# A change to a kernel

A Trainium2 kernel in raw Bass. Each change is traced through the code before it is run; then its result is given, and at the end why.

## The inputs

From the reference program:

~~~python
D_MODEL = 1024
BATCH = 1
SEQ = 256
DEPTH = 2
HEAD_DIM = 64
N_MIXERS = 2
DSW_GROUPS = ((128, 1), (512, 4), (2048, 16))
DSW_N_GROUPS = len(DSW_GROUPS)
DSW_HEADS_PER_GROUP = D_MODEL // (2 * HEAD_DIM)
DSW_HEADS = DSW_N_GROUPS * DSW_HEADS_PER_GROUP
DSW_OUT_WIDTH = DSW_HEADS_PER_GROUP * HEAD_DIM
MOBA_HEADS = D_MODEL // HEAD_DIM
MOBA_BLOCK = 256
MOBA_TOPK = 3
MOBA_Q_CHUNK = 32
D_FF = 4 * D_MODEL
REL_BUCKETS = 32
REL_MAX_DISTANCE = 2048
BIAS_HEADS = max(DSW_HEADS, MOBA_HEADS)
N_A_LAYERS = (DEPTH + 1) // 2
N_B_LAYERS = DEPTH // 2
EPS = 1e-6
NEG = -1e30
SCALE = HEAD_DIM ** -0.5
CTX_LEN = 256
GRID_W = 64
ROPE_THETA = 10000.0
QBLK = 128
A_HEADS = (D_MODEL // 2) // HEAD_DIM
A_KV_HEADS = A_HEADS // 4
A_WIDTH = A_HEADS * HEAD_DIM
B_WIDTH = D_MODEL - A_WIDTH
CONV_WIDTH = 31
AB_IN = A_WIDTH + 2 * A_KV_HEADS * HEAD_DIM + 2 * B_WIDTH
C_HEADS = (D_MODEL // 2) // HEAD_DIM
C_KV_HEADS = C_HEADS // 4
C_WIDTH = C_HEADS * HEAD_DIM
WINDOW = 128
def setup_inputs(seed=0):
    out = dict(first_inputs(seed))
    for name, value in second_inputs(seed + 1).items():
        if name != "x":
            out[name + "_2"] = value
    return out
def setup_inputs(seed=0):
    import zlib
    import numpy as np
    out = dict(_drawn_inputs(seed))
    spreads = {}
    factors = {'norm_mix': 4.647,
     'norm_ffn': 3.232,
     'a_q_gain': 8.0,
     'a_k_gain': 8.0,
     'b_q_gain': 8.0,
     'b_k_gain': 8.0,
     'ctx_2': 3.723,
     'mod_b_2': 2.802,
     'ln1_g_2': 8.0,
     'ln2_g_2': 5.759,
     'q_norm_a_2': 8.0,
     'k_norm_a_2': 8.0,
     'conv_b_2': 8.0,
     'conv_ln_g_2': 8.0,
     'conv_ln_b_2': 8.0,
     'q_norm_c_2': 8.0,
     'k_norm_c_2': 22.826,
     'sink_c_2': 8.0,
     'pool_scale_2': 8.0,
     'rt_grp_b_2': 8.0,
     'rt_exp_b_2': 8.0}
    for name, (base, spread) in spreads.items():
        noise = np.random.default_rng([zlib.crc32(name.encode()), seed]).standard_normal(out[name].shape)
        drawn = base * np.exp(spread * noise) if base else spread * noise
        out[name] = jnp.asarray(drawn.astype(out[name].dtype))
    for name, factor in factors.items():
        out[name] = (out[name] * factor).astype(out[name].dtype)
    return out
~~~

## The kernel

This version passes the check below. Parts that the changes do not touch are left out, as marked.

~~~python
from contextlib import ExitStack
import numpy as np
import concourse.bass as bass
from concourse import mybir
def Record(**fields):
    return type("Record", (), fields)
F32, I32, U32 = mybir.dt.float32, mybir.dt.int32, mybir.dt.uint32
ALU, ACT, AX = mybir.AluOpType, mybir.ActivationFunctionType, mybir.AxisListType.X
P = 128
D = 1024
KD = D // P
SEQ = CTX = 256
HD = 64
SCALE = HD ** -0.5
EPS = 1e-6
NEG = -1e30
BANK = 512
# ... lines 18 to 29 left out
EG, EPG = 4, 8
# ... lines 31 to 122 left out
    def tiles(self, n, trips=1):
# ... lines 124 to 133 left out
class Count:
    def __init__(self, eng, sem, start=0):
        self.eng, self.sem, self.n = eng, sem, start
# ... lines 137 to 139 left out
    def wait(self):
        self.eng.wait_ge(self.sem, self.n)
def build(nc, ins, out):
    ctx = ExitStack()
    with ctx:
# ... lines 145 to 163 left out
        hx = sb("hx", [P, 2, D])
        xn = sb("xn", [P, 2, D])
# ... lines 166 to 178 left out
        PS = ctx.enter_context(nc.psum_tensor("PS", [P, 8, BANK], F32))
# ... lines 180 to 182 left out
        ident = C("ident")
        def area(off, *shape):
            n = int(np.prod(shape))
            assert off + n <= ARENA, (off, n)
            a = arena[:, off:off + n]
            if len(shape) == 2:
                return a.rearrange("p (a b) -> p a b", a=shape[0])
            if len(shape) == 3:
                return a.rearrange("p (a b c) -> p a b c", a=shape[0], b=shape[1])
            return a
        XT = area(0, KD, SEQ + CTX)
# ... lines 194 to 202 left out
        tokens_d = dram("tokens_d", (SEQ + CTX, D))
        rows_d = dram("rows_d", (SEQ + CTX, 4, D))
        mod_d = dram("mod_d", (2, 2, 6 * D))
        R = Ring()
# ... lines 207 to 230 left out
        T_cd, T_cdo = R.tiles(3), R.tiles(2)
# ... lines 232 to 234 left out
        def use(tile, i=0):
            return i * tile.per + tile.first
        def tile_full(eng, tile, i=0):
            eng.wait_ge(full[tile.slot], (use(tile, i) + 1) * 16)
        def tile_used(eng, tile, i=0):
# ... lines 240 to 245 left out
        def norm_stage(src, dst, gain, shift, ready, bank=0, col=0, spare=None):
            s, b = shared("norm", squares=2, root=2, norm=2, turned=4, out_act=4, out_dve=4)
            return Record(src=src, dst=dst, gain=gain, shift=shift, ready=ready, s=s, b=b, bank=bank,
                           squares=[xn[:, t] if spare is None else spare for t in range(2)],
                           total=small[:, col:col + 2], root=small[:, col + 4:col + 6],
                           inverse=small[:, col + 6:col + 8],
                           turned=(s.turned, b.turned + 4),
                           done=[(s.out_act, b.out_act + 4), (s.out_dve, b.out_dve + 4)],
                           read=[(s.norm, b.norm + 2), (s.squares, b.squares + 2)])
        def raw_norm_stage(src, gain, added, order, banks, col, inverse_col):
            rooted = int(order is BY_TOKENS)
            s, b = shared("norm", squares=2, root=rooted, norm=rooted, turned=4, out_act=2, out_dve=2)
            return Record(src=src, gain=gain, added=added, order=order, banks=banks, s=s, b=b,
                          total=small[:, col:col + 2], eps2=small[:, col + 2:col + 4], root=small[:, col + 4:col + 6],
                          inverse=small[:, inverse_col:inverse_col + 2],
# ... lines 261 to 263 left out
        def own_steps(dve):
            return counts.setdefault("own", Count(dve, s_own))
        def at(eng, *events):
            for s, v in events:
                eng.wait_ge(s, v)
        def pe_norm(pe, n):
            for t in range(2):
                pe.wait_ge(n.s.norm, n.b.norm + t + 1)
                for k in range(KD):
                    col = (k % 2) * SEQ + t * P
                    mm = pe.transpose(PS[:, n.bank + k // 2, col:col + P], xn[:, t, k * P:(k + 1) * P], ident)
                    if t == 1 and k % 2:
                        mm.then_inc(n.s.turned, 1)
        def pe_raw_turn(pe, n, i):
# ... lines 278 to 282 left out
            mm.then_inc(n.s.turned, 1)
        def act_raw_out(act, n, i):
            t, h = n.order[i]
            act.wait_ge(n.s.turned, n.b.turned + i + 1)
# ... lines 287 to 289 left out
            out.then_inc(n.s.out_act, 1)
        def dve_raw_out(dve, n, i):
            t, h = n.order[i]
            dve.wait_ge(n.s.turned, n.b.turned + i + 1)
            dve.tensor_tensor(XL[:, 4 * h:4 * h + 4, t * P:(t + 1) * P],
                              PS[:, n.banks[i], :].rearrange("p (k t) -> p k t", k=4),
                              n.gain[:, 4 * h:4 * h + 4].unsqueeze(2).to_broadcast([P, 4, P]), ALU.mult)\
               .then_inc(n.s.out_dve, 1)
        def act_raw_square(act, n, t):
            for h in range(2):
                at(act, *n.added(t, h))
            act.activation(xn[:, t], n.src[:, t], ACT.Square, accum_out=n.total[:, t:t + 1]).then_inc(n.s.squares, 1)
        def act_raw_root(act, n):
            act.wait_ge(n.s.squares, n.b.squares + 2)
            root(act, n.root, n.total, D).then_inc(n.s.root, 1)
        def dve_raw_scales(dve, n):
            dve.wait_ge(n.s.root, n.b.root + 1)
            own = own_steps(dve)
            own(dve.tensor_scalar(n.eps2, n.total, EPS / D, EPS * EPS, ALU.mult, ALU.add))
            dve.reciprocal(n.inverse, n.root).then_inc(n.s.norm, 1)
            own.wait()
        def dve_raw_square_inverse(dve, n):
            dve.wait_ge(n.s.squares, n.b.squares + 2)
            own = own_steps(dve)
            own(dve.tensor_scalar(n.eps2, n.total, 1.0 / D, EPS, ALU.mult, ALU.add))
            own.wait()
            own(dve.reciprocal(n.inverse, n.eps2))
            own.wait()
        def pe_awake(pe, bank, n):
            for _ in range(n):
                pe.matmul(PS[:, bank, :], ones, const[:, 0:BANK], start=True, stop=True)
        def root(act, dst, total, n, eps=None):
# ... lines 322 to 324 left out
        def act_norm_sums(act, n, tiles=(0, 1)):
# ... lines 326 to 329 left out
        def act_norm_sum(act, n, t):
            act.activation(n.squares[t], n.src[:, t], ACT.Square, accum_out=n.total[:, t:t + 1])\
               .then_inc(n.s.squares, 1)
            act.wait_ge(n.s.squares, n.b.squares + t + 1)
            root(act, n.root[:, t:t + 1], n.total[:, t:t + 1], D).then_inc(n.s.root, 1)
        def act_norm(act, n, table_ready=()):
            act_norm_sums(act, n)
            at(act, *table_ready)
            norm_out(act, n, 0)
        def dve_norm_rows(dve, n):
            own = own_steps(dve)
            at(dve, *n.ready)
            for t in range(2):
                dve.wait_ge(n.s.root, n.b.root + t + 1)
                own(dve.reciprocal(n.inverse[:, t:t + 1], n.root[:, t:t + 1]))
                own.wait()
                dve.tensor_scalar(xn[:, t], n.src[:, t], n.inverse[:, t:t + 1], None, ALU.mult)\
                   .then_inc(n.s.norm, 1)
        def dve_norm(dve, n, between=None):
            dve_norm_rows(dve, n)
# ... lines 350 to 355 stand in the diff
                    eng.wait_ge(n.s.turned, n.b.turned + k // 2 + 1)
                src, dst = PS[:, n.bank + k // 2, (k % 2) * SEQ:(k % 2 + 1) * SEQ], n.dst[:, k, :]
                g, b = n.gain[:, k:k + 1], None if n.shift is None else n.shift[:, k:k + 1]
                if half == 0:
                    if b is None:
                        eng.activation(dst, src, ACT.Copy, scale=g).then_inc(n.s.out_act, 1)
                    else:
                        eng.activation(dst, src, ACT.Identity, scale=g, bias=b).then_inc(n.s.out_act, 1)
                elif b is None:
                    eng.tensor_scalar(dst, src, g, None, ALU.mult).then_inc(n.s.out_dve, 1)
                else:
                    eng.tensor_scalar(dst, src, g, b, ALU.mult, ALU.add).then_inc(n.s.out_dve, 1)
        def qkv_stage(src, units, normed, squares, rotated=None, hold=False, raw=None, halves=None):
            n = sum(bool(w.qk) for w in units)
            released = 0 if hold else len({id(w.tile) for w in units})
            s, b = shared("heads", product=len(units) - released, square=n, sum=n,
                          root=n, norm=n, turned=n, out=n, value=sum(w.v is not None for w in units))
# ... lines 373 to 395 left out
        def heads(n, dst, gain=None, rope=None, dup=1):
# ... lines 397 to 427 left out
        def quad_stage(raw, single, quads, dst_of, normed, squares, buffers, sums, mixed, t1, t2, halves=None):
# ... lines 429 to 440 left out
            s, b0 = shared("heads", product=first + 5 * n_q, square=n_qk, sum=n_qk, root=n_qk, norm=n_qk,
                           turned=n_qk, out=n_qk, value=n_v)
# ... lines 443 to 626 left out
        def dve_head_norm(dve, q, w, own, between=None):
# ... lines 628 to 715 left out
        def dve_qkv(dve, q, between=None):
            own = own_steps(dve)
            for u, w in enumerate(q.units):
# ... lines 719 to 733 left out
                dst = q.normed[:, w.n % 3, 0:h * w.qk.dup * HD].rearrange("p (h c d) -> p h c d", c=w.qk.dup, d=HD)
# ... lines 735 to 757 left out
        def paired_attention(steps, ready, probs, turned, turned_bank, score_bank, score_bufs, out_bank, biased=True,
                             sinks=None):
# ... lines 760 to 823 left out
        def act_pairs(act, a, between=None):
            s, b0, n = a.s, a.b, len(a.steps)
            for i in range(n + 1):
                if i < n:
                    for u in range(2):
# ... lines 829 to 832 left out
                        else:
# ... lines 834 to 836 left out
                            src, scale = pair_scores(a, i, u), SCALE
# ... lines 838 to 853 left out
        def dve_pairs(dve, a, between=None):
            s, b0, n, own = a.s, a.b, len(a.steps), own_steps(dve)
# ... lines 856 to 871 left out
            def plain_tops(i):
                bank = a.score_bank(i, 0)
# ... lines 874 to 897 left out
        def proj_stage(src, units, ready, temp=None, bank=lambda u: u % 8):
            n = len(units)
            s, b = shared("project", product=n - len({id(w.tile) for w in units}),
                          gated=n * (units[0].gate is not None), added=n)
            products = 0
            for u, w in enumerate(units):
                if all(later.tile is not w.tile for later in units[u + 1:]):
                    w.done = (used[w.tile.slot], w.tile.first + 1)
                else:
                    products += 1
                    w.done = (s.product, b.product + products)
            return Record(src=src, units=units, s=s, b=b, ready=ready, done=[(s.added, b.added + n)], bank=bank,
                           temp=temp if temp is not None else xn[:, :, 0:BANK])
        def pe_proj(pe, x, first=0):
            at(pe, *x.ready)
            for u, w in enumerate(x.units):
                if u < first:
                    continue
                tile_full(pe, w.tile)
                if u >= 8:
                    pe.wait_ge(x.s.added, x.b.added + u - 7)
                for i, (k, rhs) in enumerate(w.terms):
                    mm = pe.matmul(PS[:, x.bank(u), :], x.src(k)[:, w.t * P:(w.t + 1) * P], rhs,
                                   start=(i == 0), stop=(i == len(w.terms) - 1))
                mm.then_inc(w.done[0], 1)
        def pe_proj_part(pe, x, u, first, last):
            w = x.units[u]
            tile_full(pe, w.tile)
            for i in range(first, last):
                k, rhs = w.terms[i]
                mm = pe.matmul(PS[:, x.bank(u), :], x.src(k)[:, w.t * P:(w.t + 1) * P], rhs,
                               start=(i == 0), stop=(i == len(w.terms) - 1))
            if last == len(w.terms):
                mm.then_inc(w.done[0], 1)
        def dve_proj(dve, x, units=None):
            for u, w in enumerate(x.units):
                if units is not None and u not in units:
                    continue
                gated = x.temp[:, u % 2, :]
                at(dve, w.done)
                src = PS[:, x.bank(u), :]
                if w.gate is not None:
                    dve.tensor_tensor(gated, src, w.gate, ALU.mult).then_inc(x.s.gated, 1)
                    dve.wait_ge(x.s.gated, x.b.gated + u + 1)
                    src = gated
                dve.tensor_tensor(w.res, w.res, src, ALU.add).then_inc(x.s.added, 1)
# ... lines 944 to 1137 left out
        def paired_steps(pairs, groups, k_pair0, v, bias_of, ready_of, out):
            steps = []
            for p in range(pairs):
                for t in range(2):
                    scores, values, keys = [], [[], []], P * (t + 1)
                    for g in range(groups):
                        c = g * GH // 2 + p
                        for u in range(2):
                            half = slice(u * HD, (u + 1) * HD)
                            scores.append((u, g * keys, qkT[half, c, t * P:(t + 1) * P], qkT[half, k_pair0 + c, 0:keys]))
                            values[u] += [v[:, kt, (2 * c + u) * HD:(2 * c + u + 1) * HD] for kt in range(t + 1)]
                    steps.append(Record(scores=scores, values=values, width=groups * keys,
                                         bias=[bias_of(p, u)[:, :, SEQ - keys:SEQ] for u in range(2)],
# ... lines 1151 to 1196 left out
        def pe_logits(pe, m, tiles):
            pe.wait_ge(m.s.weights, m.b.weights + 64)
            for t in tiles:
                for k in range(KD):
                    mm = pe.matmul(PS[:, 4, t * (EG + NE):(t + 1) * (EG + NE)], XT[:, k, t * P:(t + 1) * P],
                                   m.rw[:, k, :], start=(k == 0), stop=(k == KD - 1))
            mm.then_inc(m.s.logits, 1)
# ... lines 1204 to 1207 left out
        def mid_ready(eng, tile):
            if tile.slot is None:
                eng.wait_ge(tile.loaded, tile.loaded_at)
            else:
                tile_full(eng, tile)
        def mid_done(tile):
            return tile.done if tile.slot is None else used[tile.slot]
        def mid_used(eng, tile):
            if tile.slot is None:
# ... lines 1217 to 1231 stand in the diff
            for t in range(T):
                mm = pe.matmul(PS[:, 5, (t + 1) * NE:(T + 1) * NE].rearrange("p (t e) -> p t e", e=NE), ones,
                               m.picked[:, t:t + 1, :].to_broadcast([P, T - t, NE]), start=False, stop=(t == T - 1))
            mm.then_inc(s.rank, 1)
            def slot_ids(marks, first, width):
                for half in range(2):
                    for n in range(2 * T):
                        mm = pe.matmul(PS[half * CAP:(half + 1) * CAP, 7, first:first + width], m.slot_hot[:, n, :],
                                       marks[:, n, :], start=(n == 0), stop=(n == 2 * T - 1))
# ... lines 1241 to 1247 stand in the diff
                                   Xg[0:CAP, u, :].rearrange("p (m k) -> p k m", k=KD)[:, k, :],
                                   ident[0:CAP, 0:CAP], start=True, stop=True, is_transpose=k > 0)
                mm.then_inc(done, 1)
# ... lines 1251 to 1259 left out
            def turn_h(done):
                for k in range(4):
                    mm = pe.matmul(PS[:, 6, k * CAP:(k + 1) * CAP],
                                   hid[CAP:P, :].rearrange("p (m k) -> p k m", k=4)[:, k, :], ident[CAP:P, CAP:P],
# ... lines 1264 to 1344 left out
                    pe.wait_ge(o.step, i * STEPS + Y_COPIED)
        def combine_order(T):
# ... lines 1347 to 1359 stand in the diff
                               accum_out=m.gsum[:, t:t + 1]).then_inc(s.group_exp, 1)
            act.wait_ge(s.expert_gap, b0.expert_gap + 1)
            act.activation(m.ratio, m.gap, ACT.Exp).then_inc(s.expert_exp, 1)
# ... lines 1363 to 1369 left out
            def x_out(u, done):
                act.copy(XgT[:, u, :], PS[:, 4 + u, :]).then_inc(done, 1)
            def swish_gate(u, done):
                act.activation(swish[CAP:P, :], PS[0:CAP, u, :], ACT.Silu).then_inc(done, 1)
            def y_out(u, done):
                act.copy(Yo[:, u, :], PS[:, 2 + u, :]).then_inc(done, 1)
# ... lines 1376 to 1427 left out
            for n, t in enumerate(combine_order(T)):
                act.wait_ge(s.fetched[n], (b0.fetched0, b0.fetched2)[n // 2] + 16)
                act.activation(fetched[:, n, 0, :], fetched[:, n, 0, :], ACT.Copy, scale=m.wts[:, 0, t:t + 1])\
                   .then_inc(s.weighted, 1)
        def dve_moe(dve, m, first=None, after=None):
            s, b0, T, n = m.s, m.b, m.tiles, 2 * m.tiles
            step = own_steps(dve)
            def do(ins):
                step(ins)
                step.wait()
# ... lines 1438 to 1440 left out
                return a.to_broadcast(shape)
            def flat(a):
# ... lines 1443 to 1449 stand in the diff
            groups, shape = m.logits[:, :, 0:EG], [P, T, EG]
            do(dve.tensor_reduce(m.gtop, groups, AX, ALU.max))
            do(dve.tensor_tensor(m.gmark, groups, over(m.gtop, shape, 2), ALU.is_equal))
# ... lines 1453 to 1456 left out
            do(dve.scalar_tensor_tensor(m.masked, m.masked, NEG, m.logits[:, :, EG:], ALU.mult, ALU.add))
# ... lines 1458 to 1465 left out
            dve.tensor_scalar(m.ngtop, m.gtop, -1.0, None, ALU.mult).then_inc(s.group_top, 1)
            dve.tensor_tensor(m.gap, m.etop[:, :, 1], m.etop[:, :, 0], ALU.subtract).then_inc(s.expert_gap, 1)
# ... lines 1468 to 1488 left out
                row_done(dve.tensor_scalar(m.row[:, first:last], PS[:, 7, first:last], -2.0, C("half"),
                                           ALU.mult, ALU.add))
# ... lines 1491 to 1525 left out
            def weights():
                dve.wait_ge(s.expert_exp, b0.expert_exp + 1)
                dve.wait_ge(s.group_exp, b0.group_exp + T)
# ... lines 1529 to 1673 left out
        def shift_of(l, j, which):
            c = l * 96 + j * 48 + 24 * which
            return modT[:, c:c + KD]
        def gain_of(l, j, which):
            c = ((l * 2 + j) * 2 + which) * KD
            return modg[:, c:c + KD]
        second = [Record(l=l) for l in range(2)]
        for L in second:
            l = L.l
            L.s, L.b = shared("layer", rope_loaded=48, rope_ready=6, gate1=16 * (2 - l), gate2=16 * (2 - l))
        s_mod = sems("mod", "rows turned copied gain")
        s_cx = sem("ctx_loaded")
        mod_ready = [(s_mod.copied, 1), (s_mod.gain, 4)]
        L = second[0]
        L.nc = norm_stage(cx, XT[:, :, SEQ:SEQ + CTX], gain_of(0, 1, 0), shift_of(0, 1, 0),
                          [(s_cx, 16)] + mod_ready)
        L.nx = norm_stage(hx, XT[:, :, 0:SEQ], gain_of(0, 0, 0), shift_of(0, 0, 0), f_b.done + mod_ready)
        Tq, Tk = T_ab[0:2]
        def attention_units(Tq, Tk, q_tiles, k_tiles, qg, kg):
            us = []
            for t in q_tiles:
                rope = (rope_tab[:, 0, 0, t * HD:(t + 1) * HD], rope_tab[:, 0, 1, t * HD:(t + 1) * HD]) if t < 2 else None
                us.append(unit(Tq, t, qk=heads(8, qT2[:, :, t * P:(t + 1) * P], rope=rope,
                                               gain=None if rope else vcol(qg))))
            for t in k_tiles:
                rope = (rope_tab[:, 1, 0, t * HD:(t + 1) * HD], rope_tab[:, 1, 1, t * HD:(t + 1) * HD]) if t < 2 else None
                us.append(unit(Tk, t, width=256, qk=heads(2, kT2[:, :, t * P:(t + 1) * P], rope=rope, dup=2,
                                                          gain=None if rope else vcol(kg)), v=v2[:, t, :], v_src=P))
            return us
        L.qc = qkv_stage(XT, attention_units(Tq, Tk, (2, 3), (2, 3), "q_norm_a_2", "k_norm_a_2"), hold=True, **rope_bufs)
        L.q = qkv_stage(XT, attention_units(Tq, Tk, (0, 1), (0, 1), "q_norm_a_2", "k_norm_a_2"), **rope_bufs)
        def grouped_steps(tiles, out, keys_of, bias_of=None):
            steps = []
            for p in range(4):
                kv = p // 2
                for t in range(tiles):
                    k0, k1 = keys_of(t)
                    halves = [slice(u * HD, (u + 1) * HD) for u in range(2)]
                    steps.append(Record(
# ... lines 1713 to 1715 left out
                        bias=[bias_of(t)] * 2 if bias_of else None, bias_ready=[]))
# ... lines 1717 to 1732 left out
        s_conv = sems("conv", "w_rows w_turned w_ready taps diagonal product evicted part pooled mean centred squared var root inverse scaled out")
        CONV_PE, CONV_POOL, CONV_DVE = 3, 2, 2
        parts = [modacc[:, 2, :], modacc[:, 3, :], modbias[:, :]]
        DIAGS = 2 * D // P
        diags = xn[:, :, :].rearrange("p a (n c) -> p (a n) c", c=P)
        glu_done = [(s_glu.out, 8)]
        conv_done = [(s_conv.taps, 2 * CONV_DVE * TAPS), (s_conv.evicted, 1), (s_conv.pooled, TAPS - 1)]
        L.at = second_attention(grouped_steps(4, ot_ab, lambda t: (0, 512) if t < 2 else (SEQ, SEQ + CTX)),
                                L.qc.done + L.q.done + glu_done, 6, biased=False)
        def out_units(T, *groups):
# ... lines 1743 to 1754 stand in the diff
                          spare=area(12544, D))
        pooled_in = area(7168, 2, BANK)
        units = attention_units(T_cd[0], T_cd[1], (0, 1), (0, 1, 2, 3), "q_norm_c_2", "k_norm_c_2")
        units += [unit(T_cd[2], t, v=pooled_in[:, t, :]) for t in range(2)]
        L.q = qkv_stage(XT, units, **rope_bufs)
# ... lines 1760 to 1762 left out
        pooled = xn[:, :, :].rearrange("p a b -> p (a b)")[:, 0:4 * SEQ].rearrange("p (a b) -> p a b", a=4)
        MT1 = area(4096, 8, SEQ)
        s_band = sems("band", "loaded table weights sinks")
        s_pool = sems("pool", "mean out")
        pool_steps, pool_base = shared("quads", mixed=1, copied=1)
        sinks = small[:, 128:144].rearrange("p (s h) -> p s h", s=2)
        s_nsinks = sem("sinks_negated")
        L.at = second_attention(
            grouped_steps(2, MT1, lambda t: (0, 512), lambda t: band[:, t:t + 1, :]),
# ... lines 1772 to 1778 stand in the diff
        hid = area(4608, BANK)
        hidT = area(12288, 4, CAP)
        Yo = area(12544, 2, BANK)
        token_rows = area(6144, 2, D)
# ... lines 1783 to 1786 left out
        spare_pieces = (
            dict(gate_a=always_free,
                 down_a=[(area(0, 4, D), 0)],
                 gate_b=[(modacc[:, :, :], 0), (xn[:, :, :].rearrange("p a (b c) -> p (a b) c", c=BANK), 4)],
                 up_b=[(eighths(16576, 4), 0), (eighths(10240, 4), 4)]),
            dict(gate_a=[(eighths(8192, 4), 0), (eighths(15616, 4), 4)],
                 up_a=always_free,
                 down_a=[(area(0, 4, D), 0)],
                 gate_b=[(modacc[:, :, :], 0), (xn[:, :, :].rearrange("p a (b c) -> p (a b) c", c=BANK), 4)],
                 up_b=[(eighths(17664, 3), 0), (modbias[:, :].rearrange("p (a b) -> p a b", a=1), 3),
                       (eighths(10240, 4), 4)]))
        def moe_stage(l, tiles, T):
            m = Record(l=l, tiles=tiles, T=T, over=blocks_most(tiles * P) - NE)
# ... lines 1800 to 1812 stand in the diff
            m.spare = {}
            for n, part in enumerate([p for p in ("gate_a", "up_a", "down_a", "gate_b", "up_b") if p in spare_pieces[l]]):
# ... lines 1815 to 1822 left out
            m.s.token_stored = (m.s.token_stored0, m.s.token_stored1)
# ... lines 1824 to 1849 left out
        moes = [moe_stage(0, 4, T_moe[0]),
# ... lines 1851 to 1863 left out
        for name, row in VEC.items():
# ... lines 1865 to 1876 left out
        def vector_loads(eng, loaded, which):
            for dst, src in vector_rows[which]:
                eng.dma_start(dst, src).then_inc(loaded, 16)
        def expert(w, l, e, k):
            return w[l, bass.ds(e, 1), :, :].rearrange("a (p k) n -> p (a k) n", k=k)
        def spare_source(part):
            name, half = part.split("_")
# ... lines 1884 to 1886 left out
        def spare_load(eng, m, part, *which):
# ... lines 1888 to 1890 left out
            for n in which:
                piece, first = tile.pieces[n]
                eng.dma_start(piece, src[:, first:first + piece.shape[1], :]).then_inc(tile.loaded, 16)
# ... lines 1894 to 2002 left out
        def _(pe):
# ... lines 2004 to 2029 left out
            def turn_mod(l, bank):
                pe.wait_ge(s_mod.rows, 16 * (l + 1))
                pe.transpose(PS[:, bank, 0:96], modrows[0:96, l, :], ident[0:96, 0:96]).then_inc(s_mod.turned, 1)
# ... lines 2033 to 2101 left out
            for u in range(2):
                pe_proj_part(pe, L0.pr, u, 0, 4)
# ... lines 2104 to 2107 left out
            for u in range(2, 6):
                pe_proj_part(pe, L0.pr, u, 0, 4)
            pe.wait_ge(s_conv.out, 4)
            for u in range(6):
# ... lines 2112 to 2125 stand in the diff
            at(pe, *L1.nx.done)
            pe_qkv(pe, L1.q)
            at(pe, *L1.q.done)
            pe_pairs(pe, L1.at)
            at(pe, *L1.at.done)
            at(pe, (s_band.table, 16), (s_band.weights, 16))
# ... lines 2132 to 2136 left out
            mm.then_inc(s_pool.mean, 1)
            pe.wait_ge(pool_steps.copied, pool_base.copied + 1)
            for g in range(4):
# ... lines 2140 to 2151 stand in the diff
            vector_loads(act, s_vfirst, slice(0, 1))
            vector_loads(act, s_vrows, slice(1, N_VACT))
            act.dma_start(diag, ins["shape_diag"]).then_inc(s_diag, 16)
# ... lines 2155 to 2214 left out
            def pool_parts(first, last):
                for k in range(first, min(last, TAPS)):
                    src = glu[:, CONV_POOL, :, k:k + SEQ]
                    if k == 0:
                        act.activation(conv[:, CONV_POOL], src, ACT.Identity, bias=vcol("conv_b_2", CONV_POOL),
                                       scale=convw[:, CONV_POOL, 0:1]).then_inc(s_conv.part, 1)
# ... lines 2221 to 2223 left out
                    act.activation(parts[k % len(parts)].rearrange("p (s t) -> p s t", s=2), src, ACT.Copy,
                                   scale=convw[:, CONV_POOL, k:k + 1]).then_inc(s_conv.part, 1)
# ... lines 2226 to 2231 left out
            act.activation(conv2[:, CONV_PE, :], PS[:, 7, :], ACT.Identity, bias=vcol("conv_b_2", CONV_PE))\
# ... lines 2233 to 2237 left out
            root(act, conv_sq[:, 1, :], PS[:, 7, :], BANK).then_inc(s_conv.root, 1)
            for c in range(4):
                act.wait_ge(s_conv.scaled, c + 1)
                act.activation(MT[:, 4 + c, :], conv2[:, c, :], ACT.Silu, bias=vcol("conv_ln_b_2", c),
                               scale=vcol("conv_ln_g_2", c)).then_inc(s_conv.out, 1)
            at(act, (s_mod.turned, 2), (s_conv.pooled, TAPS - 1), *L0.at.done)
            spare_load(act, moes[0], "gate_a", 0)
            spare_load(act, moes[0], "gate_b", 0)
            spare_load(act, moes[0], "up_b", 0)
# ... lines 2247 to 2254 stand in the diff
            act_norm_sum(act, L1.nx, 0)
            norm_out(act, L1.nc, 0)
            act_norm_sums(act, L1.nx, tiles=(1,))
# ... lines 2258 to 2260 left out
            act.wait_ge(s_pool.mean, 1)
            act.copy(pooled.rearrange("p a b -> p (a b)"), PS[:, 0:2, :].rearrange("p a b -> p (a b)"))\
               .then_inc(pool_steps.copied, 1)
            act.wait_ge(pool_steps.mixed, pool_base.mixed + 1)
            for g in range(4):
                act.activation(MT1[:, 4 + g, :], PS[:, 2 + g // 2, (g % 2) * SEQ:(g % 2 + 1) * SEQ], ACT.Copy,
                               scale=vcol("pool_scale_2", g)).then_inc(s_pool.out, 1)
            at(act, *L1.at.done)
            spare_load(act, moes[1], "up_a", 0, 1)
            spare_load(act, moes[1], "gate_b", 0)
# ... lines 2271 to 2278 stand in the diff
            dve.memset(silu_c[:, :, :], 0.0).then_inc(s_set, 1)
            dve.memset(ones, 1.0).then_inc(s_set, 1)
# ... lines 2281 to 2295 left out
            own = own_steps(dve)
# ... lines 2297 to 2311 left out
            def modulation(l, bank):
                dve.wait_ge(s_mod.turned, l + 1)
                dve.tensor_copy(modT[:, l * 96:(l + 1) * 96], PS[:, bank, 0:96]).then_inc(s_mod.copied, 1)
                dve.wait_ge(s_mod.copied, l + 1)
                for j in range(2):
                    for which in range(2):
                        sc = l * 96 + j * 48 + 24 * which + 8
                        dve.scalar_tensor_tensor(gain_of(l, j, which), modT[:, sc:sc + KD], 1.0,
                                                 vcol(("ln1_g_2", "ln2_g_2")[which], l * KD, KD), ALU.add, ALU.mult)\
                           .then_inc(s_mod.gain, 1)
# ... lines 2322 to 2342 left out
            def rope_tables(L):
                dve.wait_ge(L.s.rope_loaded, L.b.rope_loaded + 48)
                for v in range(2):
                    gain = rope_gain[:, v, :]
                    tab = rope_tab[:, v, 0, :].rearrange("p (t d) -> p t d", t=2)
                    dve.tensor_tensor(tab, rope_src[:, 0, :].rearrange("p (t d) -> p t d", t=2),
                                      gain.unsqueeze(1).to_broadcast([P, 2, HD]), ALU.mult).then_inc(L.s.rope_ready, 1)
                    tab = rope_tab[:, v, 1, :].rearrange("p (t d) -> p t d", t=2)
                    src = rope_src[:, 1, :].rearrange("p (t d) -> p t d", t=2)
                    for a, b in ((0, HD // 2), (HD // 2, 0)):
                        dve.tensor_tensor(tab[:, :, a:a + HD // 2], src[:, :, a:a + HD // 2],
                                          gain[:, b:b + HD // 2].unsqueeze(1).to_broadcast([P, 2, HD // 2]),
                                          ALU.mult).then_inc(L.s.rope_ready, 1)
# ... lines 2356 to 2371 left out
            def tap(n):
                stream, k, c = 1 - n // (CONV_DVE * TAPS), n // CONV_DVE % TAPS, n % CONV_DVE
                src, dst = glu[:, c, stream, k:k + SEQ], conv[:, c, stream, :]
# ... lines 2375 to 2407 left out
            dve.wait_ge(s_conv.root, 1)
            dve.reciprocal(conv_sq[:, 2, :], conv_sq[:, 1, :]).then_inc(s_conv.inverse, 1)
            dve.wait_ge(s_conv.inverse, 1)
# ... lines 2411 to 2413 left out
            dve.wait_ge(L0.s.gate1, L0.b.gate1 + 32)
            dve_proj(dve, L0.pr, range(4))
# ... lines 2416 to 2424 stand in the diff
            dve_moe(dve, moes[0], first=lambda: rope_tables(L1), after=norms_beside)
            at(dve, L1.nc.turned)
# ... lines 2427 to 2430 left out
            at(dve, L1.nx.turned)
            dve_qkv(dve, L1.q)
            dve.wait_ge(s_band.sinks, 16)
            dve.tensor_scalar(sinks[:, 1, :], sinks[:, 0, :], -1.0, None, ALU.mult).then_inc(s_nsinks, 1)
# ... lines 2435 to 2443 stand in the diff
            vector_loads(pool, s_vrows_pool, slice(N_VACT, N_VLOADS))
            pool.wait_ge(s_bsb, 2)
            def bias_store(rows, dst):
                for first in range(0, dst.shape[0], 8):
                    src = bass.AP(tensor=rows.tensor, offset=rows.offset + first * ARENA + P - 1,
                                  ap=[[ARENA, 8], [-1, P], [1, SEQ]])
                    pool.dma_start(dst[first:first + 8], src).then_inc(s_bd, 16)
# ... lines 2451 to 2455 left out
            def bias_load_b(half):
                pool.dma_start(bias_bufs_b[half], bias_b[8 * half:8 * half + 8].rearrange("h p k -> p h k"))\
                    .then_inc(s_bias[half], 16)
# ... lines 2459 to 2481 left out
            def rope_loads(L, q_name, k_name):
                pool.dma_start(rope_src.rearrange("p a b -> p (a b)"), ins["shape_rope"]).then_inc(L.s.rope_loaded, 16)
                for v, name in enumerate((q_name, k_name)):
                    pool.dma_start(rope_gain[:, v, :], ins[name][0:1, :].to_broadcast([P, HD]))\
                        .then_inc(L.s.rope_loaded, 16)
            def gate_loads(L, which, streams, sem):
                c = slice((3 * which + 2) * D, (3 * which + 3) * D)
                for j in range(streams):
                    pool.dma_start(gates[:, j, :], mod_d[L.l, j:j + 1, c].to_broadcast([P, D])).then_inc(sem, 16)
# ... lines 2491 to 2512 left out
            pool.dma_start(pool_w, ins["pool_w_2"][0].rearrange("g c d -> c g d")).then_inc(s_band.weights, 16)
# ... lines 2514 to 2525 left out
    arrays.update(shape_table=table, shape_diag=diag, shape_rope=rope, shape_window=window, shape_pool=band)
    ins = {name: nc.dram_tensor(name, a.shape, mybir.dt.from_np(a.dtype), kind="ExternalInput").ap()
           for name, a in arrays.items()}
# ... lines 2529 to 2531 left out
~~~

## The check

Each version is built for the chip and then run in the instruction-level simulator with its race detector on. The run must end, and the outputs must be finite and agree with the reference within bounds. A version can fail by a data race, a semaphore race, a deadlock, NaN or inf, wrong values, a read of memory that it has not written, or a refusal by the build. The simulator fills memory that was never written with NaN and refuses most reads of bytes that still belong to an earlier tile.

## Change 1, to the kernel above

~~~diff
--- before.py
+++ after.py
@@ -350,6 +350,37 @@
             if between:
                 between()
             norm_out(dve, n, 1)
+        def tile_done(n, t):
+            return [(n.s.out_act, n.b.out_act + 2 * (t + 1)), (n.s.out_dve, n.b.out_dve + 2 * (t + 1))]
+        def pe_norm_tile(pe, n, t):
+            pe.wait_ge(n.s.norm, n.b.norm + t + 1)
+            if t:
+                at(pe, *tile_done(n, t - 1))
+            for k in range(KD):
+                mm = pe.transpose(PS[:, n.bank + k // 4, (k % 4) * P:(k % 4 + 1) * P], xn[:, t, k * P:(k + 1) * P], ident)
+                if k % 4 == 3:
+                    mm.then_inc(n.s.turned, 1)
+        def act_norm_tile(act, n, t):
+            at(act, *n.tile_ready[t])
+            act_norm_sum(act, n, t)
+        def dve_norm_tile(dve, n, t):
+            own = own_steps(dve)
+            dve.wait_ge(n.s.root, n.b.root + t + 1)
+            own(dve.reciprocal(n.inverse[:, t:t + 1], n.root[:, t:t + 1]))
+            own.wait()
+            dve.tensor_scalar(xn[:, t], n.src[:, t], n.inverse[:, t:t + 1], None, ALU.mult).then_inc(n.s.norm, 1)
+        def norm_tile_out(eng, n, t, half):
+            eng.wait_ge(n.s.turned, n.b.turned + 2 * t + half + 1)
+            for i in range(4):
+                k = 4 * half + i
+                src, dst = PS[:, n.bank + half, i * P:(i + 1) * P], n.dst[:, k, t * P:(t + 1) * P]
+                g, b = n.gain[:, k:k + 1], n.shift[:, k:k + 1]
+                if half == 0:
+                    ins = eng.activation(dst, src, ACT.Identity, scale=g, bias=b)
+                else:
+                    ins = eng.tensor_scalar(dst, src, g, b, ALU.mult, ALU.add)
+                if i % 2:
+                    ins.then_inc((n.s.out_act, n.s.out_dve)[half], 1)
         def norm_out(eng, n, half):
             for k in range(4 * half, 4 * half + 4):
                 if k % 2 == 0:
@@ -1217,15 +1248,22 @@
                 eng.wait_ge(tile.done, tile.done_at)
             else:
                 tile_used(eng, tile)
+        def pe_token(pe, m, n):
+            t, bank = m.token_order[n], m.token_banks[n % 2]
+            if n >= 2:
+                pe.wait_ge(m.s.token_copied, m.b.token_copied + n - 1)
+            for k in range(KD):
+                mm = pe.transpose(PS[:, bank + k // 4, (k % 4) * P:(k % 4 + 1) * P], XT[:, k, t * P:(t + 1) * P], ident)
+            mm.then_inc(m.s.token_turned, 1)
+        def act_token(act, m, n):
+            s, t, bank = m.s, m.token_order[n], m.token_banks[n % 2]
+            act.wait_ge(s.token_turned, m.b.token_turned + n + 1)
+            row = (xn, token_rows)[t // 2][:, t % 2, :]
+            act.copy(row, PS[:, bank:bank + 2, :].rearrange("p a b -> p (a b)")).then_inc(s.token_copied, 1)
+            act.wait_ge(s.token_copied, m.b.token_copied + n + 1)
+            act.dma_start(tokens_d[t * P:(t + 1) * P, :], row).then_inc(s.token_stored[t % 2], 16)
         def pe_moe(pe, m):
             s, b0, T = m.s, m.b, m.tiles
-            for t in range(T):
-                if t >= 2:
-                    pe.wait_ge(s.token_copied, b0.token_copied + t - 1)
-                for k in range(KD):
-                    mm = pe.transpose(PS[:, 2 * (t % 2) + k // 4, (k % 4) * P:(k % 4 + 1) * P],
-                                      XT[:, k, t * P:(t + 1) * P], ident)
-                mm.then_inc(s.token_turned, 1)
             pe.wait_ge(s.picked, b0.picked + 1)
             pe.matmul(PS[:, 5, 0:(T + 1) * NE], C("before"), m.picked.rearrange("p t e -> p (t e)"),
                       start=True, stop=False)
@@ -1241,7 +1279,7 @@
                     mm.then_inc(s.ids, 1)
             pe.wait_ge(s.placed, b0.placed + 1)
             slot_ids(m.hot_token.rearrange("p j t e -> p (j t) e"), 0, NE)
-            at(pe, (s.token_copied, T))
+            at(pe, (s.token_copied, b0.token_copied + T))
             def turn_x(u, done):
                 for k in range(KD):
                     mm = pe.matmul(PS[:, 4 + u, k * CAP:(k + 1) * CAP],
@@ -1347,13 +1385,6 @@
             return (2, 3, 0, 1)[4 - T:] if T == 4 else (0, 1)
         def act_moe(act, m):
             s, b0, T = m.s, m.b, m.tiles
-            for t in range(T):
-                act.wait_ge(s.token_turned, b0.token_turned + t + 1)
-                row = (xn, token_rows)[t // 2][:, t % 2, :]
-                act.copy(row, PS[:, 2 * (t % 2):2 * (t % 2) + 2, :].rearrange("p a b -> p (a b)"))\
-                   .then_inc(s.token_copied, 1)
-                act.wait_ge(s.token_copied, b0.token_copied + t + 1)
-                act.dma_start(tokens_d[t * P:(t + 1) * P, :], row).then_inc(s.token_stored[t % 2], 16)
             act.wait_ge(s.group_top, b0.group_top + 1)
             for t in range(T):
                 act.activation(m.gexp[:, t, :], m.logits[:, t, 0:EG], ACT.Exp, bias=m.ngtop[:, t:t + 1],
@@ -1443,7 +1474,7 @@
                 return a.rearrange("p a b -> p (a b)")
             dve.memset(Xg[0:CAP], 0.0).then_inc(s.cleared, 1)
             do(dve.memset(m.picked[:, T, :], 0.0))
-            dve.wait_ge(s.logits, b0.logits + T // 2)
+            dve.wait_ge(s.logits, b0.logits + T)
             dve.wait_ge(s.weights, b0.weights + 64)
             do(dve.tensor_tensor(m.logits, PS[:, 4, 0:T * (EG + NE)].rearrange("p (t e) -> p t e", t=T),
                                  over(m.rb, [P, T, EG + NE], 1), ALU.add))
@@ -1743,12 +1774,13 @@
             return [Record(tile=T[h], t=t, terms=[(k, w8(T[h])[:, k, :]) for k in range(8)],
                             res=(hx, cx)[t // 2][:, t % 2, h * BANK:(h + 1) * BANK],
                             gate=gates[:, t // 2, h * BANK:(h + 1) * BANK])
-                    for tiles in groups for h in range(2) for t in tiles]
+                    for tiles in groups for t in tiles for h in range(2)]
         L.pr = proj_stage(lambda k: ot_ab[:, k, :] if k < 4 else MT[:, k, :], out_units(T_abo, (2, 3), (0, 1)),
                           L.at.done, temp=area(12288, 2, BANK))
         L.nc2 = norm_stage(cx, XT[:, :, SEQ:SEQ + CTX], gain_of(0, 1, 1), shift_of(0, 1, 1),
                            [(L.pr.s.added, L.pr.b.added + 4)])
         L.nx2 = norm_stage(hx, XT[:, :, 0:SEQ], gain_of(0, 0, 1), shift_of(0, 0, 1), L.pr.done)
+        L.nx2.tile_ready = [[(L.pr.s.added, L.pr.b.added + 6 + 2 * t)] for t in range(2)]
         L = second[1]
         L.nc = norm_stage(cx, XT[:, :, SEQ:SEQ + CTX], gain_of(1, 1, 0), shift_of(1, 1, 0), [])
         L.nx = norm_stage(hx, XT[:, :, 0:SEQ], gain_of(1, 0, 0), shift_of(1, 0, 0), [], bank=4, col=8,
@@ -1772,7 +1804,8 @@
             L.q.done + [(s_band.loaded, 16), (s_nsinks, 1)], 7,
             sinks=lambda p, u, sign: sinks[:, (1 - sign) // 2, 2 * p:2 * p + 2][:, u if isinstance(u, slice) else slice(u, u + 1)])
         L.pr = proj_stage(lambda k: MT1[:, k, :], out_units(T_cdo, (0, 1)), L.at.done + [(s_pool.out, 4)])
-        L.nx2 = norm_stage(hx, XT[:, :, 0:SEQ], gain_of(1, 0, 1), shift_of(1, 0, 1), L.pr.done)
+        L.nx2 = norm_stage(hx, XT[:, :, 0:SEQ], gain_of(1, 0, 1), shift_of(1, 0, 1), L.pr.done, bank=5)
+        L.nx2.tile_ready = [[(L.pr.s.added, L.pr.b.added + 2 + 2 * t)] for t in range(2)]
         Xg = area(4096, 2, D)
         XgT = area(6144, 2, BANK)
         swish = area(4096, BANK)
@@ -1800,13 +1833,14 @@
             m.blocks = NE + m.over
             T2, E = tiles // 2 * 16, NE // 2 * 16
             m.s, m.b = shared("moe", token_turned=tiles, token_copied=tiles, token_stored0=T2, token_stored1=T2,
-                              weights=64, logits=tiles // 2, group_top=1, group_exp=tiles, expert_gap=1, expert_exp=1,
+                              weights=64, logits=tiles, group_top=1, group_exp=tiles, expert_gap=1, expert_exp=1,
                               picked=1, rank=1, placed=2, ids=4, routed=3, row_known=2, cleared=1, gathered0=E, gathered1=E,
                               x_turned=NE, xT=NE, swish=NE, hidden=NE, h_turned=NE, hT=NE, y_copied=NE + 2,
                               y_stored0=E, y_stored1=E, stored=1, combined=tiles,
                               fetched0=16, fetched1=16, fetched2=8 * (tiles - 2), fetched3=8 * (tiles - 2),
                               weighted=tiles, weights_ready=1, spare_used=4 + l,
                               spare_loaded=16 * sum(len(pieces) for pieces in spare_pieces[l].values()))
+            m.token_order, m.token_banks = (((0, 2, 1, 3), (2, 6)), ((0, 1), (0, 2)))[l]
             m.o = sems(f"over{l}", "full down_full down gathered step y_stored")
             m.done = [(m.s.combined, m.b.combined + tiles)]
             all_loaded = m.b.spare_loaded + 16 * sum(len(pieces) for pieces in spare_pieces[l].values())
@@ -2112,14 +2146,21 @@
                 pe_proj_part(pe, L0.pr, u, 4, 8)
             at(pe, *L0.nc2.ready)
             pe_norm(pe, L0.nc2)
-            for u in range(6, 8):
-                pe_proj_part(pe, L0.pr, u, 0, 8)
+            pe_proj_part(pe, L0.pr, 6, 0, 8)
             at(pe, *L0.nc2.done)
+            pe_norm_tile(pe, L0.nx2, 0)
+            pe_proj_part(pe, L0.pr, 7, 0, 8)
             pe.wait_ge(L0.pr.s.added, L0.pr.b.added + 5)
-            pe_logits(pe, moes[0], (2, 3))
-            pe_norm(pe, L0.nx2)
+            at(pe, *tile_done(L0.nx2, 0))
+            pe_logits(pe, moes[0], (0,))
+            pe_token(pe, moes[0], 0)
+            pe_logits(pe, moes[0], (2,))
+            pe_norm_tile(pe, L0.nx2, 1)
+            pe_logits(pe, moes[0], (3,))
             at(pe, *L0.nx2.done)
-            pe_logits(pe, moes[0], (0, 1))
+            pe_logits(pe, moes[0], (1,))
+            for n in range(1, 4):
+                pe_token(pe, moes[0], n)
             pe_moe(pe, moes[0])
             pe_norm(pe, L1.nc)
             pe_norm(pe, L1.nx)
@@ -2140,12 +2181,20 @@
                 mm = pe.matmul(PS[:, 2 + g // 2, (g % 2) * SEQ:(g % 2 + 1) * SEQ], pool_w[:, g, :], pooled[:, g, :],
                                start=True, stop=True)
             mm.then_inc(pool_steps.mixed, 1)
-            pe_proj(pe, L1.pr)
-            at(pe, *L1.pr.done)
-            pe_awake(pe, 7, 3)
-            pe_norm(pe, L1.nx2)
+            at(pe, *L1.pr.ready)
+            for u in range(3):
+                pe_proj_part(pe, L1.pr, u, 0, 8)
+            pe_norm_tile(pe, L1.nx2, 0)
+            pe_proj_part(pe, L1.pr, 3, 0, 8)
+            at(pe, *tile_done(L1.nx2, 0))
+            pe_logits(pe, moes[1], (0,))
+            pe_token(pe, moes[1], 0)
+            pe_awake(pe, 7, 2)
+            pe_norm_tile(pe, L1.nx2, 1)
+            pe_awake(pe, 7, 1)
             at(pe, *L1.nx2.done)
-            pe_logits(pe, moes[1], (0, 1))
+            pe_logits(pe, moes[1], (1,))
+            pe_token(pe, moes[1], 1)
             pe_moe(pe, moes[1])
         @block.scalar
         def _(act):
@@ -2247,8 +2296,14 @@
             act_root_table(act)
             act_norm(act, L0.nc2)
             at(act, L0.nc2.turned)
-            act_norm(act, L0.nx2)
+            act_norm_tile(act, L0.nx2, 0)
+            norm_tile_out(act, L0.nx2, 0, 0)
+            act_norm_tile(act, L0.nx2, 1)
             spare_load(act, moes[0], "up_b", 1)
+            act_token(act, moes[0], 0)
+            norm_tile_out(act, L0.nx2, 1, 0)
+            for n in range(1, 4):
+                act_token(act, moes[0], n)
             act_moe(act, moes[0])
             act_norm_sums(act, L1.nc)
             act.wait_ge(moes[0].s.combined, moes[0].b.combined + 3)
@@ -2271,8 +2326,13 @@
             spare_load(act, moes[1], "gate_a", 0, 1)
             spare_load(act, moes[1], "up_b", 0, 1)
             act_root_table(act)
-            act_norm(act, L1.nx2)
+            act_norm_tile(act, L1.nx2, 0)
+            norm_tile_out(act, L1.nx2, 0, 0)
+            act_norm_tile(act, L1.nx2, 1)
             spare_load(act, moes[1], "up_b", 2)
+            act_token(act, moes[1], 0)
+            norm_tile_out(act, L1.nx2, 1, 0)
+            act_token(act, moes[1], 1)
             act_moe(act, moes[1])
         @block.vector
         def _(dve):
@@ -2416,9 +2476,13 @@
             dve_norm_rows(dve, L0.nc2)
             dve_proj(dve, L0.pr, range(4, 6))
             norm_out(dve, L0.nc2, 1)
-            dve_proj(dve, L0.pr, range(6, 8))
             at(dve, L0.nc2.turned)
-            dve_norm(dve, L0.nx2)
+            dve_norm_tile(dve, L0.nx2, 0)
+            dve_proj(dve, L0.pr, (6,))
+            norm_tile_out(dve, L0.nx2, 0, 1)
+            dve_proj(dve, L0.pr, (7,))
+            dve_norm_tile(dve, L0.nx2, 1)
+            norm_tile_out(dve, L0.nx2, 1, 1)
             def norms_beside(n):
                 if n == 2:
                     dve_norm_rows(dve, L1.nc)
@@ -2435,9 +2499,13 @@
             dve.wait_ge(s_nsinks, 1)
             dve_pairs(dve, L1.at)
             dve.wait_ge(L1.s.gate1, L1.b.gate1 + 16)
-            dve_proj(dve, L1.pr)
-            at(dve, *L1.pr.done)
-            dve_norm(dve, L1.nx2)
+            dve_proj(dve, L1.pr, range(2))
+            dve_norm_tile(dve, L1.nx2, 0)
+            dve_proj(dve, L1.pr, (2,))
+            norm_tile_out(dve, L1.nx2, 0, 1)
+            dve_proj(dve, L1.pr, (3,))
+            dve_norm_tile(dve, L1.nx2, 1)
+            norm_tile_out(dve, L1.nx2, 1, 1)
             dve_moe(dve, moes[1])
         @block.gpsimd
         def _(pool):
~~~

### Trace

1. The hunks, in order.
- Norm helpers: `tile_done`, `pe_norm_tile`, `act_norm_tile`, `dve_norm_tile` and `norm_tile_out` work on one token tile, in `xn[:, t]` and banks `n.bank` and `n.bank+1`, with sems `norm`, `turned`, `out_act`, `out_dve`.
- `pe_token`/`act_token` replace the loops in `pe_moe`/`act_moe`, using `token_order` and `token_banks`. The `token_copied` wait gains its base.
- `dve_moe` waits for `logits` + T, and the sem allotment becomes `tiles`.
- `out_units` swaps the t and h loops.
- `L.nx2.tile_ready` is added for both layers. Layer 1's `nx2` moves to bank 5.
- The PE, Activation and Vector streams interleave projection units, norm tiles, logits and tokens.

2. Unit order in layer 0. The groups (2,3),(0,1) with t outside h give units 0..7 = (t2,h0),(t2,h1),(t3,h0),(t3,h1),(t0,h0),(t0,h1),(t1,h0),(t1,h1). `nc2` is ready at added+4, which covers t2 and t3. `tile_ready` is added+6 for t0 and added+8 for t1, and both cover both halves of `hx`. The last unit on T[0] is now 6 and on T[1] is 7. The `w.done` loop recomputes this: products 1..6 go to units 0..5, and the count n-2 = 6 agrees. The issue order 0..5, 6, 7 keeps the counts in step. Lines 2104 to 2107 are left out, so nothing is concluded from them.

3. Semaphore counts. `norm_tile_out` increments at i=1 and i=3, so each half gives 2 per tile and 4 over two tiles. `n.done` asks for +4 and `tile_done(n,0)` for +2. `turned` rises by 2 per tile, and half 1 of tile 1 waits for 2+1+1 = 4. `logits` rises 4 times in layer 0 (tiles 0,2,3,1) and twice in layer 1, matching T and the allotment. All counts close.

4. Does layer 0 deadlock? PE runs norm `nc2`, unit 6 and the `nc2.done` wait, then needs norm+1. DVE gets root+1 because Activation needs only added+6, reached by units 4 and 5. PE then issues unit 7. DVE adds unit 6, drains half 1 of tile 0 and adds unit 7, which gives added+8. Activation squares tile 1, and its root lets DVE give norm+2. Before that, PE needs `tile_done` 0, and both engines drain tile 0 first. `act_token(0)` follows PE's first token. There is no cycle.

5. PSUM in layer 0. Tile 0 turns go to banks 0 and 1, after `nc2.done` released 0..3. Logits take bank 4 after added+5, when unit 4 has been read. Token 0 uses banks 2 and 3. Token 1 (t2) uses banks 6 and 7, where units 6 and 7 lay. These were added before `act_norm_sum` of tile 1 could start, and PE waits for `nx2.done` before that token. Token 2 waits for copied+1 and token 3 for copied+2. The groups in bank 4 are serial on PE, so a start that clears bits harms no open sum. This closes.

6. SBUF in layer 0: does `act_token` overwrite a normalized row still in use? Token 0 writes `xn[:, 0]`. Its wait on `token_turned` follows PE's transposes of that row, and the Trainium skill's tensor engine page states that matmuls complete in program order. Token t=1 writes `xn[:, 1]` after tile 1's turn in the same way. The projection temp is `area(12288, 2, BANK)`, outside `xn`, so `dve_proj(…, (6,))` and `(7,)` leave `xn` alone. `up_b` piece 1 at 10240..12288 now follows the added+8 wait in `act_norm_tile(1)`, so the projection has ended. The two stored sems each keep their former order (0 then 2, 1 then 3).

7. Banks in layer 1. Projection units use 0..3, norm turns 5 and 6, wake-ups 7 and logits 4. Token 0 uses 0 and 1, and token 1 uses 2 and 3. Units 0 and 1 were read before added+2, which precedes norm+1. Units 2 and 3 were read before added+4, which precedes tile 1's norm and `nx2.done`. `L1.at.done` and `s_pool.out` are waited for before the projection. No conflict is found.

8. Does the same SBUF argument hold in layer 1? There the stage is `proj_stage(lambda k: MT1[:, k, :], out_units(T_cdo, (0, 1)), L.at.done + [(s_pool.out, 4)])`, with no `temp`. The default is `temp if temp is not None else xn[:, :, 0:BANK]`. Every unit of `out_units` has a gate, so `gated = x.temp[:, u % 2, :]` is written: units 0 and 2 write `xn[:, 0, 0:512]`, units 1 and 3 `xn[:, 1, 0:512]`.

9. The Vector stream is now `dve_proj(range(2))`, `dve_norm_tile(0)`, `dve_proj((2,))`, `norm_tile_out(0, 1)`, `dve_proj((3,))`, `dve_norm_tile(1)`. The norm writes all 1024 columns of `xn[:, 0]` and increments `norm` to +1. Unit 2 then waits on `w.done` and writes `xn[:, 0, 0:512]` with `dve.tensor_tensor(gated, src, w.gate, ALU.mult)`.

10. Does `w.done` of unit 2 order that write after PE's reads? PE's stream is `for u in range(3): pe_proj_part(...)`, then `pe_norm_tile(pe, L1.nx2, 0)`. Unit 2's increment is on its last matmul, before the eight transposes. Those read `xn[:, 0, 0:1024]` after norm+1, four of them (k = 0..3) from the overwritten 512 columns. Vector's wait on `turned` stands in `norm_tile_out(0,1)`, after the gated write. The gate wait is for gate1+16, a load before the projection. Nothing orders the write with the transposes. In time they also meet: Vector can start unit 2 just after the norm that releases PE.

11. Unit 3 writes `xn[:, 1, 0:512]`, while Activation squares tile 1 only after added+4. Tile 0's squares write `xn[:, 0]` after added+2, and unit 2's gated write comes after root+1. Those two close, and the pair in step 10 stays open.

12. Weighing. Layer 0 is free of the fault because its temp lies elsewhere. In layer 1 the gated product of unit 2 shares the first 512 columns of `xn[:, 0]` with the row PE is transposing, on every schedule without an ordering wait. Wrong values for tokens 0..127 could follow from the same overlap, but the race detector should meet the unordered pair first. No hang or build refusal is seen ahead of it. The forecast is a data race in SBUF.

Verdict before the run: it fails with a data race (chance of passing: 4 in 100).

### Result

The version failed with a data race.

~~~text
PsumBankConflict: PSUM bank conflict (core 0): PE WRITE(PS) and the earlier Activation READ(PS) both use PSUM bank 7, partitions 0-31, and nothing orders them: the earlier instruction is Activation instruction #468 and engine PE is only synchronized with Activation instructions through #464.
Prior Instruction I-6500 : ACT TensorCopy wait:S[moe_token_turned]>=4 out=[dt.float32@arena_set+7168:[[22424, 128], [1, 1024]]] in=[dt.float32@PS_set+3072:[[4096, 128], [1, 1024]]]  update:S[moe_token_copied]++1
Current Instruction I-3981 :  PE Matmult wait:S[moe_placed]>=1 out=[dt.float32@PS_set+3584:[[4096, 64], [1, 32]]] in=[dt.float32@arena_set+14396:[[22424, 128], [1, 32]], dt.float32@arena_set+15332:[[22424, 128], [1, 64]]] start_tensor_calc=True stop_tensor_calc=False tile_size=(128, 64) tile_position=(0, 0) 
~~~

## Trying a fix

PE's matmul, waiting for `moe_placed` >= 1, writes PS offset 3584, which is bank 7. It is the first `slot_ids`, with width 32. The earlier Activation copy, waiting for `moe_token_turned` >= 4, reads 1024 elements from offset 3072: banks 6 and 7, token n=3. The change's `token_banks` (2, 6) put tokens there; before, they used banks 0 to 3. The printed wait for `token_copied` + T stands only after `slot_ids`, and `placed` comes from Vector. PE needs all T copies before that write, so the wait moves up one line; keeping the banks keeps the change. Layer 1's tokens avoid bank 7. The trace's step 10 still holds: unit 2's gated write needs both `turned` increments of layer 1's tile 0, so Vector waits for them first.

~~~diff
--- before.py
+++ after.py
@@ -1279,6 +1279,6 @@
                     mm.then_inc(s.ids, 1)
             pe.wait_ge(s.placed, b0.placed + 1)
+            at(pe, (s.token_copied, b0.token_copied + T))
             slot_ids(m.hot_token.rearrange("p j t e -> p (j t) e"), 0, NE)
-            at(pe, (s.token_copied, b0.token_copied + T))
             def turn_x(u, done):
                 for k in range(KD):
@@ -2502,4 +2502,5 @@
             dve_proj(dve, L1.pr, range(2))
             dve_norm_tile(dve, L1.nx2, 0)
+            at(dve, (L1.nx2.s.turned, L1.nx2.b.turned + 2))
             dve_proj(dve, L1.pr, (2,))
             norm_tile_out(dve, L1.nx2, 0, 1)
~~~

Activation makes all T copies before `act_moe`, so the earlier PE wait needs nothing from the expert stage and orders bank 7. PE turns layer 1's tile 0 after norm+1 and before unit 3, so Vector's wait for `turned` + 2 can be met, and the next `turned` increments need norm+2, given later. No count changes. The remaining risk is a left-out reader or load that relied on the old token or projection order. Chance of passing: 80 in 100.

The patched version passed the check.

The run confirms that both waits can be met and that the check finds no further fault; the patched version was not run on a chip. It cures the bank 7 conflict, giving up the overlap of the first `slot_ids` with the last copy, in layer 1 needlessly. The Vector wait was not tested alone. "needs both `turned` increments" is false: the first already follows k = 0..3, which alone read the shared columns. "`placed` comes from Vector" rests on left-out lines.

## Why change 1 failed

The Trainium skill's PSUM page states the deciding rule: accesses by different engines must be ordered by bank and quadrant. On a chip an overlap in time would raise `PSUM_COLLISION`, whatever the columns, and could corrupt the rows of token tile 3. Before the change the late wait was enough in layer 0, since the writes ahead of it went to banks 5 and 7. For the scratch in `xn`, a write needs a wait that covers the other engine's last read of those columns.

The trace in hindsight. The outcome was forecast, but by another cause than the reported one. Step 5 decided it: on banks 6 and 7 it checked what used them beforehand and ended "This closes", without looking at what `pe_moe` writes next.

Step 12 put the SBUF pair first, but the detector stopped in layer 0.

Steps 8 to 10 hold on a second fault that the code supports and no message shows. The patched version orders it, so the pass does not settle it separately.

To carry over. When a change moves a PSUM staging buffer to other banks, list the accesses to those banks by engines other than the copying one between the last fill and the first wait on its copy out, including those in the unchanged function that follows. When a norm is moved between projection units, check that the units' scratch is not the norm's row buffer, or that a wait orders each scratch write after the last read of the shared columns.
